# Reciprocal row sum rebuilt on one SBUF ring, one product buffer and one eight-bank PSUM tile, with a hand-ordered schedule and products split between engines

A Trainium2 kernel in Tile, reviewed for correctness before it was run.

## The reference

~~~python
import numpy as np
def setup_inputs():
    batch, seq, dim = 32, 512, 1024
    return {
        "x": np.abs(np.random.randn(batch, seq, dim)).astype(np.float32) + 1e-6,
    }
def reference(x: np.ndarray) -> np.ndarray:
    return np.sum(1.0 / x, axis=-1).astype(np.float32)
import numpy as _np_drawn
_drawn = setup_inputs
def setup_inputs():
    _np_drawn.random.seed(35531676)
    return _drawn()
~~~

## The kernel before

This version passed the check below.

~~~python
from contextlib import ExitStack
import concourse.bass as bass
import concourse.tile as tile
from concourse import bass_utils, mybir
from concourse._compat import with_exitstack
from concourse.hw_specs import get_activation_tables
from concourse.masks import make_identity
@with_exitstack
def kernel_body(
    ctx: ExitStack,
    tc: tile.TileContext,
    x: bass.AP,
    out: bass.AP,
):
    nc = tc.nc
    f32 = mybir.dt.float32
    P = 128
    D = 1024
    H = D // 2
    F = 128
    S = float(2**17)
    GP, DV = nc.gpsimd, nc.vector
    A, B, C = (2, 0, GP, False), (2, 0, GP, True), (1, 1, GP, False)
    GROUPS = (
        [A, B, A, B, C, B, A, B] * 7
        + [A, B, A, B, A]
        + [(1, 0, GP, True), (1, 0, GP, False)] * 2
        + [(1, 0, GP, True), (1, 0, DV, True)]
    )
    Ln = mybir.ActivationFunctionType.Ln
    Exp = mybir.ActivationFunctionType.Exp
    mult = mybir.AluOpType.mult
    add = mybir.AluOpType.add
    x_v = x.flatten_outer_dims().rearrange("(p f) d -> p f d", p=P)
    out_v = out.flatten().rearrange("(p f) -> p f", p=P)
    act_sets = list(get_activation_tables(nc.m.arch).keys())
    nc.scalar.add_instruction(
        mybir.InstLoadActFuncSet(
            name=nc.get_next_instruction_name(),
            act_func_set_id=act_sets.index("natural_log_exp_and_others"),
            ins=[],
            outs=[],
        )
    )
    xpool = ctx.enter_context(tc.tile_pool(name="xpool", bufs=16))
    ppool = ctx.enter_context(tc.tile_pool(name="ppool", bufs=4))
    opool = ctx.enter_context(tc.tile_pool(name="opool", bufs=1))
    rpool = ctx.enter_context(
        tc.tile_pool(name="rpool", bufs=2, space=bass.MemoryType.PSUM)
    )
    spool = ctx.enter_context(
        tc.tile_pool(name="spool", bufs=2, space=bass.MemoryType.PSUM)
    )
    sums = opool.tile([P, F], f32)
    ident = opool.tile([P, P], f32)
    make_identity(nc, ident)
    c0 = 0
    for np_, ns, eng, on_pe in GROUPS:
        n = np_ + ns
        xt = xpool.tile([P, n, D], f32, tag="xt")
        nc.sync.dma_start(out=xt, in_=x_v[:, c0 : c0 + n, :])
        pr = ppool.tile([P, np_, H], f32, tag="pr")
        eng.tensor_tensor(out=pr, in0=xt[:, :np_, :H], in1=xt[:, :np_, H:], op=mult)
        if on_pe:
            sm = spool.tile([P, np_, H], f32, tag="sm")
            for j in range(np_):
                for h in range(2):
                    nc.tensor.matmul(
                        sm[:, j, :],
                        lhsT=ident,
                        rhs=xt[:, j, h * H : (h + 1) * H],
                        start=h == 0,
                        stop=h == 1,
                    )
        for j in range(np_, n):
            nc.scalar.activation(out=xt[:, j, :], in_=xt[:, j, :], func=Ln)
            nc.scalar.activation(
                out=xt[:, j, :],
                in_=xt[:, j, :],
                func=Exp,
                scale=-1.0,
                accum_out=sums[:, c0 + j : c0 + j + 1],
            )
        nc.scalar.activation(out=pr, in_=pr, func=Ln, scale=S)
        if on_pe:
            rc = pr
        else:
            rc = rpool.tile([P, np_, H], f32, tag="rc")
        nc.scalar.activation(out=rc, in_=pr, func=Exp, scale=-1.0)
        for j in range(np_):
            if on_pe:
                row, rec = rc[:, j, :], sm[:, j, :]
            else:
                row = xt[:, j, :].rearrange("p (h e) -> p h e", h=2)
                rec = rc[:, j, :].unsqueeze(1).to_broadcast([P, 2, H])
            nc.vector.tensor_tensor_reduce(
                out=row,
                in0=row,
                in1=rec,
                scale=S,
                scalar=0.0,
                op0=mult,
                op1=add,
                accum_out=sums[:, c0 + j : c0 + j + 1],
            )
        c0 += n
    assert c0 == F, c0
    nc.sync.dma_start(out=out_v, in_=sums)
_INS = ['x']
_OUTS = [((32, 512), 'float32')]
def kernel(**inputs):
    import numpy as _np
    import concourse.bacc as _bacc
    import concourse.tile as _tile
    from concourse import mybir as _mybir
    from concourse.bass_utils import run_bass_kernel_spmd as _run
    nc = _bacc.Bacc("TRN2", target_bir_lowering=False, num_devices=1)
    arrays, args = {}, []
    for name in _INS:
        a = _np.ascontiguousarray(inputs[name])
        if a.dtype.kind in "iu":
            a = a.astype(_np.int64)
        arrays[f"in_{name}_dram"] = a
        args.append(nc.dram_tensor(f"in_{name}_dram", a.shape, _mybir.dt.from_np(a.dtype), kind="ExternalInput").ap())
    for i, (shape, dtype) in enumerate(_OUTS):
        dt = _mybir.dt.from_np(_np.dtype(dtype))
        args.append(nc.dram_tensor(f"out_{i}_dram", shape, dt, kind="ExternalOutput").ap())
    with _tile.TileContext(nc) as tc:
        kernel_body(tc, *args)
    r = _run(nc, [arrays], core_ids=[0])
    got = tuple(r.results[0][f"out_{i}_dram"] for i in range(len(_OUTS)))
    return got[0]
~~~

## The change

The kernel sums 1/x over 1024 columns by pairing the halves of each row, so that one Ln and one Exp on 512 products serve a whole row. This version replaces the rotating pools with a 40-row ring for input, a 20-row buffer for products and explicit PSUM banks. Emission order is fixed by `tc.manual_schedule()`, so that large loads run far ahead of compute. Some products move from GpSimd to VectorE, either directly or with one half first copied to PSUM by an identity matmul, to balance the engines.

~~~diff
--- before.py
+++ after.py
@@ -17,17 +17,15 @@
     P = 128
     D = 1024
     H = D // 2
     F = 128
+    R = 40
+    NP = 20
     S = float(2**17)
-    GP, DV = nc.gpsimd, nc.vector
-    A, B, C = (2, 0, GP, False), (2, 0, GP, True), (1, 1, GP, False)
-    GROUPS = (
-        [A, B, A, B, C, B, A, B] * 7
-        + [A, B, A, B, A]
-        + [(1, 0, GP, True), (1, 0, GP, False)] * 2
-        + [(1, 0, GP, True), (1, 0, DV, True)]
-    )
+    LOADS = [8] * 11 + [5, 4, 3, 2, 5, 3, 3, 2, 3, 3, 1, 1, 2, 2, 1]
+    GROUPS = [(3, "A"), (4, "B")] * 14 + [(n, "B") for n in (4, 4, 4, 4, 4, 4, 3, 2, 1)]
+    V = {6 + 7 * i for i in range(14)} | {105, 108, 109}
+    W = {99, 101, 103, 104, 113, 115, 117, 118, 120, 121, 122, 123, 125}
     Ln = mybir.ActivationFunctionType.Ln
     Exp = mybir.ActivationFunctionType.Exp
     mult = mybir.AluOpType.mult
     add = mybir.AluOpType.add
@@ -41,72 +39,135 @@
             ins=[],
             outs=[],
         )
     )
-    xpool = ctx.enter_context(tc.tile_pool(name="xpool", bufs=16))
-    ppool = ctx.enter_context(tc.tile_pool(name="ppool", bufs=4))
-    opool = ctx.enter_context(tc.tile_pool(name="opool", bufs=1))
-    rpool = ctx.enter_context(
-        tc.tile_pool(name="rpool", bufs=2, space=bass.MemoryType.PSUM)
+    pool = ctx.enter_context(tc.tile_pool(name="pool", bufs=1))
+    pspool = ctx.enter_context(
+        tc.tile_pool(name="pspool", bufs=1, space=bass.MemoryType.PSUM)
     )
-    spool = ctx.enter_context(
-        tc.tile_pool(name="spool", bufs=2, space=bass.MemoryType.PSUM)
-    )
-    sums = opool.tile([P, F], f32)
-    ident = opool.tile([P, P], f32)
+    ring = pool.tile([P, R, D], f32)
+    prod = pool.tile([P, NP, H], f32)
+    sums = pool.tile([P, F], f32)
+    ident = pool.tile([P, P], f32)
+    ps = pspool.tile([P, 8, H], f32)
+    loads = list(LOADS)
+    loaded = 0
+    def load_one():
+        nonlocal loaded
+        n = loads.pop(0)
+        r0 = loaded
+        a = r0 % R
+        m = min(n, R - a)
+        nc.sync.dma_start(out=ring[:, a : a + m, :], in_=x_v[:, r0 : r0 + m, :])
+        if m < n:
+            nc.sync.dma_start(
+                out=ring[:, 0 : n - m, :], in_=x_v[:, r0 + m : r0 + n, :]
+            )
+        loaded += n
+    def need(r):
+        while loaded < r:
+            load_one()
+    def ahead(done):
+        while loads and loaded + loads[0] <= done + R:
+            load_one()
+    pslot = {}
+    nextp = 0
+    chains = []
+    r = 0
+    for n, kind in GROUPS:
+        if nextp + n > NP:
+            nextp = 0
+        for j in range(n):
+            pslot[r + j] = nextp + j
+        nextp = (nextp + n) % NP
+        chains.append((r, n, kind))
+        r += n
+    assert r == F and sum(LOADS) == F
+    def xs(r, h):
+        return ring[:, r % R, h * H : (h + 1) * H]
+    def pieces(r, n):
+        a = r % R
+        m = min(n, R - a)
+        return [(r, m)] + ([(r + m, n - m)] if m < n else [])
+    def product(r0, n):
+        for r, m in pieces(r0, n):
+            a, p = r % R, pslot[r]
+            nc.gpsimd.tensor_tensor(
+                out=prod[:, p : p + m, :],
+                in0=ring[:, a : a + m, :H],
+                in1=ring[:, a : a + m, H:],
+                op=mult,
+            )
+    def product_v(g):
+        for r in range(g[0], g[0] + g[1]):
+            p = pslot[r]
+            if r in V:
+                nc.tensor.matmul(
+                    ps[:, 7, :], lhsT=ident, rhs=xs(r, 1), start=True, stop=True
+                )
+                b = ps[:, 7, :]
+            elif r in W:
+                b = xs(r, 1)
+            else:
+                continue
+            nc.vector.tensor_tensor(out=prod[:, p, :], in0=xs(r, 0), in1=b, op=mult)
     make_identity(nc, ident)
-    c0 = 0
-    for np_, ns, eng, on_pe in GROUPS:
-        n = np_ + ns
-        xt = xpool.tile([P, n, D], f32, tag="xt")
-        nc.sync.dma_start(out=xt, in_=x_v[:, c0 : c0 + n, :])
-        pr = ppool.tile([P, np_, H], f32, tag="pr")
-        eng.tensor_tensor(out=pr, in0=xt[:, :np_, :H], in1=xt[:, :np_, H:], op=mult)
-        if on_pe:
-            sm = spool.tile([P, np_, H], f32, tag="sm")
-            for j in range(np_):
-                for h in range(2):
-                    nc.tensor.matmul(
-                        sm[:, j, :],
-                        lhsT=ident,
-                        rhs=xt[:, j, h * H : (h + 1) * H],
-                        start=h == 0,
-                        stop=h == 1,
-                    )
-        for j in range(np_, n):
-            nc.scalar.activation(out=xt[:, j, :], in_=xt[:, j, :], func=Ln)
-            nc.scalar.activation(
-                out=xt[:, j, :],
-                in_=xt[:, j, :],
-                func=Exp,
-                scale=-1.0,
-                accum_out=sums[:, c0 + j : c0 + j + 1],
-            )
-        nc.scalar.activation(out=pr, in_=pr, func=Ln, scale=S)
-        if on_pe:
-            rc = pr
-        else:
-            rc = rpool.tile([P, np_, H], f32, tag="rc")
-        nc.scalar.activation(out=rc, in_=pr, func=Exp, scale=-1.0)
-        for j in range(np_):
-            if on_pe:
-                row, rec = rc[:, j, :], sm[:, j, :]
+    with tc.manual_schedule():
+        ahead(0)
+        product_v(chains[0])
+        nextb = 0
+        for i, (r0, n, kind) in enumerate(chains):
+            need(r0 + n)
+            r = a = r0
+            while r <= r0 + n:
+                if r == r0 + n or r in V or r in W:
+                    if r > a:
+                        product(a, r - a)
+                    a = r + 1
+                r += 1
+            p0 = pslot[r0]
+            pg = prod[:, p0 : p0 + n, :]
+            bank = {}
+            if kind == "A":
+                rc = ps[:, 4 : 4 + n, :]
             else:
-                row = xt[:, j, :].rearrange("p (h e) -> p h e", h=2)
-                rec = rc[:, j, :].unsqueeze(1).to_broadcast([P, 2, H])
-            nc.vector.tensor_tensor_reduce(
-                out=row,
-                in0=row,
-                in1=rec,
-                scale=S,
-                scalar=0.0,
-                op0=mult,
-                op1=add,
-                accum_out=sums[:, c0 + j : c0 + j + 1],
-            )
-        c0 += n
-    assert c0 == F, c0
-    nc.sync.dma_start(out=out_v, in_=sums)
+                rc = pg
+                tail = r0 >= 98
+                for j in range(n):
+                    bank[r0 + j] = nextb if tail else j
+                    nextb = (nextb + 1) % 7 if tail else 0
+                    for h in range(2):
+                        nc.tensor.matmul(
+                            ps[:, bank[r0 + j], :],
+                            lhsT=ident,
+                            rhs=xs(r0 + j, h),
+                            start=h == 0,
+                            stop=h == 1,
+                        )
+            nc.scalar.activation(out=pg, in_=pg, func=Ln, scale=S)
+            nc.scalar.activation(out=rc, in_=pg, func=Exp, scale=-1.0)
+            if i + 1 < len(chains):
+                need(chains[i + 1][0] + chains[i + 1][1])
+                product_v(chains[i + 1])
+            for r in range(r0, r0 + n):
+                j = r - r0
+                if kind == "A":
+                    row = ring[:, r % R, :].rearrange("p (h e) -> p h e", h=2)
+                    rec = rc[:, j, :].unsqueeze(1).to_broadcast([P, 2, H])
+                else:
+                    row, rec = pg[:, j, :], ps[:, bank[r], :]
+                nc.vector.tensor_tensor_reduce(
+                    out=row,
+                    in0=row,
+                    in1=rec,
+                    scale=S,
+                    scalar=0.0,
+                    op0=mult,
+                    op1=add,
+                    accum_out=sums[:, r : r + 1],
+                )
+            ahead(r0 + n)
+        nc.sync.dma_start(out=out_v, in_=sums)
 _INS = ['x']
 _OUTS = [((32, 512), 'float32')]
 def kernel(**inputs):
     import numpy as _np
~~~

## The check

The check is the build for the chip, then a run in the instruction-level simulator with its race detector on. The run must end, and the outputs must be finite and agree with the reference within bounds. The ways it can end:

A. it passes
B. a data race: two accesses to the same memory (SBUF, PSUM or DRAM) that nothing orders, a PSUM bank conflict among them
C. a semaphore race: a wait that different increments can meet, or an increment or clear that is not ordered with a wait and can change what the wait sees
D. deadlock or hang: instructions wait on each other for ever, whether the build finds the cycle, the simulator stops, or the run times out
E. NaN or inf turns up in an output or on the way
F. wrong values: finite, but they differ from the reference by more than the check allows
G. a read of memory that was never written or still holds another tile's data, or an access out of bounds
H. the build refuses the kernel: no space, an operand or instruction that the hardware rules do not allow, or a check of the builder such as low-precision accumulation
I. the chip stops the program with an error

## The review, before the run

**Ring reuse (most at risk).** Every dependency comes from program order, so a load must be emitted after the last reader of the row it replaces.
- `ahead(r0 + n)` runs after the chain's products, matmuls and reduces, and loads only while `loaded + loads[0] <= done + R`. At done=10, rows 40–47 replace rows 0–7, which are finished.
- `need` has no such guard. After `ahead`, however, `loaded` exceeds done+32 or no loads remain. `need` asks for at most done+8, so it never loads anything.
- `LOADS` sums to 88+40=128. The only load that wraps is rows 118–120 (slots 38, 39, 0), and the second `dma_start` covers it.
- GpSimd products that wrap go through `pieces`. Rows 38–40 become (38,2) and (40,1), with matching `pslot` values.

**Product slots.**
- `GROUPS` gives 98+30=128 rows. Slots run 0–2, 3–6, 7–9, 10–13, 14–16, then 0–3, because 17+4 exceeds 20. No chain straddles the end, so `pg` is contiguous.
- A slot returns about five chains later, and its earlier Ln, Exp and reduce are already emitted by then.
- `product_v(chains[i + 1])` runs one chain early, which the buffer's depth covers.
- Every row is written exactly once before Ln. Rows in V or W are skipped by the GpSimd splitter and written by `product_v`; chain 0 is handled before the loop. V and W are disjoint. No unwritten product is read.

**PSUM.** `ps` is 8×512 fp32, exactly eight banks, and nothing else uses PSUM.
- A chains have n=3, so ScalarE writes banks 4–6. Ordinary B chains use banks 0–3. V rows use bank 7.
- The tail rotates over 0–6: 0–3, then 4,5,6,0, then 1–4, and so on. Each reuse is emitted after the reduce that read the bank.
- Rows 108 and 109 both use bank 7. The order is matmul, multiply, matmul, multiply, which same-bank tracking serialises.
- Each accumulation pair is consecutive in its own bank. By the Trainium skill's PSUM page, a first matmul clears written-bits only in its own bank, so no open sum is disturbed.
- Each VectorE instruction takes at most one PSUM input: `b = ps[:, 7, :]` against SBUF, or `rec` against SBUF.

**Deadlock.** All tiles have distinct names in `bufs=1` pools, so no slot rotates. Every wait points to an earlier instruction, and queues in program order cannot form a cycle. PE may stall on bank 7, but the VectorE multiply it waits for precedes it in the text.

**Space.** Ring 160 KiB, products 40 KiB, `sums` and `ident` 1 KiB, in total 201 KiB per partition. The SBUF page gives about 208 KiB usable. This is tight but fits.

**Shapes and dtypes.** Everything is fp32. Matmuls keep the 512-column form used before. The ScalarE write over three banks extends the earlier two-bank write. The largest load is 32 KiB per partition.

**In-place updates.** A chains overwrite their own ring rows after the product has read them. B chains leave the ring alone and overwrite `pg` after Exp. No later reader wants the old data.

**Output.** Every row has one reduce with `accum_out=sums[:, r : r + 1]`, so all 128 columns are written before the final DMA.

**Numerics.** The formula and `S = 2**17` are unchanged. Products near 1e-12 scale to about 1e-7 before Ln. The identity matmul adds only fp32 rounding to V rows, on a path the earlier kernel used for its sums.

**Python.** `nonlocal loaded` is right. The helpers' `r`, `a` and `m` are local. The splitter's reuse of `r` does no harm, because later loops reset it.

**Least trust.** `with tc.manual_schedule():` is new here. The result rests on it keeping automatic semaphores and sub-tile tracking on the few large tiles. The SBUF margin of about 7 KiB comes second.

A 0.87, B 0.03, C 0.01, D 0.02, E 0.01, F 0.01, G 0.01, H 0.04, I 0.00.

Forecast: A.

## The result

The version passed the check. It also gave the right result on a Trainium2 chip.

## Which parts matter

Each of these was run through the same check:

- the change without its part at lines 45 to 108 (from `xpool = ctx.enter_context(tc.tile_pool(name="xpool", bufs=16))`) of the kernel before: was refused by the build ("ValueError: not enough values to unpack (expected 4, got 2) /   line 127, in kernel: kernel_body(tc, *args) /   line 56, in kernel_body: for np_, ns, eng, on_pe in GROUPS:")

## Why

The change passed the check and gave the right result on a trn2 chip. The code explains this. The one run with a part left out does not: the old loop still unpacks four values from the new two-value `GROUPS`, so the build stopped in Python. It shows that the parts belong together and nothing about the risky places.

**Ring rows.** Tile takes dependencies from access history in code order, so a load must be written after the last reader of the row it replaces. `ahead(r0 + n)` stands after the chain's reduces, and `loaded + loads[0] <= done + R` admits only rows whose slot is still unused or belongs to a finished row. The first reuse comes at done=10: rows 40–47 take slots 0–7. `need` has no such bound, but it never loads. After each `ahead`, either `loaded` exceeds done+32 or nothing is left, and `need` asks for at most done+8.

With `ahead` moved above the reduces, row 47 would land in slot 7 before the reduce of row 7. Row 7 is in an A chain, which reads the ring, so its sum would be wrong (not run).

**Wrap of the ring and of the product buffer.** The GpSimd run of rows 38–40 crosses slot 39, and `pieces` cuts it into two rows and one. Without the cut, the slice would name slot 40 of a 40-slot ring. For products, `if nextp + n > NP:` sends the chain of rows 17–20 to slots 0–3. Without it, that chain would be given slot 20, which does not exist. Neither slip was run.

**Every product is written once.** The splitter in the main loop skips rows in `V` or `W`, and `product_v` writes exactly those, one chain early. A product slot comes back about five chains later, after its Ln, Exp and reduce are in the code. A row skipped by one side and missed by the other would reach Ln with no product of its own in the slot.

**PSUM banks.** A chains use banks 4–6, B chains before row 98 use 0–3, and staged rows use 7. The tail rotates with `nextb = (nextb + 1) % 7`, so it never takes bank 7. This matters because `product_v(chains[i + 1])` is written between a chain's matmuls and its reduces.

With `% 8`, row 105's sum would sit in bank 7. The staging matmul for row 108, written before the reduce of row 105, would overwrite it (not run). Between engines, Tile serialises accesses to the same bank of one tensor, which covers rows 108 and 109 sharing bank 7. Each two-matmul sum starts with `start=h == 0` and has its bank to itself, so no other start clears its bits while it is open.

**No cycle.** The tiles `ring`, `prod`, `sums`, `ident` and `ps` have distinct default tags, one tile each, so no slot is waited for. Each data wait points to an earlier instruction.

**Space and numbers.** 160 + 40 + 1 KiB per partition fits, and `ps` is exactly eight banks. Ln and Exp give 1/(S·x1·x2), and the reduce multiplies by S, so the scale cancels in both kinds of chain.

**Not settled.** No run isolates any of these guards. How `tc.manual_schedule()` orders the queues is not shown by the code. On that point the pass shows only that dependencies were kept for this program.

## On a chip

Here the chip run also gave the right result, which a simulator pass alone would have left open. The Trainium skill's page "PSUM — Partial Sum Buffer" says that overlapping accesses by two engines to one bank and quadrant are not arbitrated on the chip and can return wrong data, so two engines' accesses to the same one of banks 0–7 have to be kept apart by the generated waits. How often the chip run was repeated is not shown.

## The review in hindsight

The forecast of A was right. The step that decided it was the rule "a load must be emitted after the last reader of the row it replaces", worked out at done=10, together with the proof that `need` never loads. Without that proof the unguarded `need` would have stayed a suspicion.

The PSUM paragraph closed the risk over banks by listing the tail's banks, "0–3, then 4,5,6,0, then 1–4", which keeps bank 7 for staging. The sum 160 + 40 + 1 KiB was right, though the review kept the margin of about 7 KiB as its second doubt; the build then accepted it.

The review named `with tc.manual_schedule():` as the place of least trust, and no line of the kernel could close it; the run did, for this program. One argument was looser than the rest: "which the buffer's depth covers" gives no worked slot for a product written early, though the slot sequence listed just above it bears the claim out.

## What to carry to other kernels

When rotating pools are replaced by one large tile indexed by hand, find for each reused slot the last reader in code order, and check that the new write is written after it. Check every path that can issue that write, the unguarded ones too. Where work for the next chain is written before the present chain's readers, list the banks or slots of both with real numbers and see that they are disjoint. Test each wrap with the first run that crosses it.
